# A change to a kernel

A Trainium2 kernel in Tile. Each change is traced through the code before it is run; then its result is given, and at the end why.

## The inputs

From the reference program:

~~~python
D_MODEL = 1024
BATCH = 1
SEQ = 256
DEPTH = 2
N_META = 16
MIX_WIDTH = D_MODEL
HEAD_DIM = 64
SB_WIDTH = MIX_WIDTH // 4
SB_HEADS = SB_WIDTH // HEAD_DIM
SB_BLOCK = 128
DN_WIDTH = MIX_WIDTH // 4
DN_HEADS = DN_WIDTH // HEAD_DIM
DN_CONV = 4
DN_CHUNK = 64
S5_WIDTH = MIX_WIDTH - SB_WIDTH - DN_WIDTH
S5_GROUP = 16
S5_GROUPS = S5_WIDTH // S5_GROUP
S5_STATE = 64
D_FF = ((8 * D_MODEL // 3 + 127) // 128) * 128
IN_SPLITS = (SB_WIDTH, SB_WIDTH, SB_WIDTH, 3 * DN_WIDTH, DN_WIDTH, DN_HEADS, DN_HEADS, S5_WIDTH)
IN_WIDTH = sum(IN_SPLITS)
EPS = 1e-6
kernel_name = 'hymba_sb_deltanet_s5_macaron'
_first_inputs = setup_inputs
_narrow_inputs = setup_inputs
~~~

The reference program's inputs, by name, type and shape:

~~~text
x: float32 [1, 256, 1024]
meta_tokens: float32 [16, 1024]
ffn1_norm: float32 [2, 1024]
ffn1_w_gate: float32 [2, 1024, 2816]
ffn1_w_up: float32 [2, 1024, 2816]
ffn1_w_down: float32 [2, 2816, 1024]
mix_norm: float32 [2, 1024]
w_in: float32 [2, 1024, 2312]
sb_out_norm: float32 [2, 64]
dn_conv_w: float32 [2, 4, 768]
dn_a_log: float32 [2, 4]
dn_dt_bias: float32 [2, 4]
dn_out_norm: float32 [2, 64]
s5_a_re: float32 [2, 32, 64]
s5_a_im: float32 [2, 32, 64]
s5_log_dt: float32 [2, 32]
s5_b_re: float32 [2, 32, 64, 16]
s5_b_im: float32 [2, 32, 64, 16]
s5_c_re: float32 [2, 32, 16, 64]
s5_c_im: float32 [2, 32, 16, 64]
s5_d: float32 [2, 512]
s5_w_glu: float32 [2, 512, 512]
s5_b_glu: float32 [2, 512]
s5_out_norm: float32 [2, 512]
w_out: float32 [2, 1024, 1024]
ffn2_norm: float32 [2, 1024]
ffn2_w_gate: float32 [2, 1024, 2816]
ffn2_w_up: float32 [2, 1024, 2816]
ffn2_w_down: float32 [2, 2816, 1024]
final_norm: float32 [1024]
~~~

## The kernel

This version passes the check below. Parts that the changes do not touch are left out, as marked.

~~~python
import math
from contextlib import ExitStack
from itertools import chain
import concourse.bass as bass
import concourse.tile as tile
from concourse import mybir
from concourse._compat import with_exitstack
F32 = mybir.dt.float32
F32R = mybir.dt.float32r
BF16 = mybir.dt.bfloat16
I32 = mybir.dt.int32
AF = mybir.ActivationFunctionType
ALU = mybir.AluOpType
AX = mybir.AxisListType
PSUM = bass.MemoryType.PSUM
P = 128
NMETA = 16
SEQ = 256
T = NMETA + SEQ
TP = 288
D = 1024
NB = D // P
F = 2816
NF = F // P
INW = 2312
DEPTH = 2
NQ = 16
NCH = T // 4
EPS = 1e-6
MAGIC = 12582912.0
TWO_PI = 6.283185
NEG = -1e30
TOK = ((0, 128), (128, 128), (256, 16))
SA, SB = 1, 1
MIX = "C2 C3 U0 g U1 g g U2 g g g U3 g Q0 p0 p1 Q1 t0 p2 p3 K0 i t1 K1 a a t2 C0 a a i C1 i t3 a a i C4 i a a i C5 l i " \
      "y0 V0 i y1 V1 i y2 Z0 y3 Z1 v r r r r x r r x r n a r r r r a m S4 S6 o S0 S2"
NBUF = (3, 2, 3)
LO_POOL = 5
SET_SILU = "silu_and_others"
SET_LNEXP = "natural_log_exp_and_others"
SET_GELU = "gelu_apprx_tanh_and_others"
def bc(ap, axis, n):
    return ap.unsqueeze(axis).to_broadcast([*ap.shape[:axis], n, *ap.shape[axis:]])
def f32(ap):
    return ap.bitcast(F32)
class Trunk:
    def __init__(self, ctx, tc, a, out):
        self.ctx, self.tc, self.nc, self.a, self.out = ctx, tc, tc.nc, a, out
        pool = lambda n, b, **k: ctx.enter_context(tc.tile_pool(name=n, bufs=b, **k))
# ... lines 50 to 59 left out
    def psum(self, tag, nm):
        return self.ps.tile([P, 512], F32, tag=tag, name=nm, bufs=2)
    def order(self, after, before):
        self.tc.add_manual_dep(
            after, before.name,
            mybir.DependencyInfo(mybir.DependencyClass.NoSync, mybir.DependencyReason.DATA),
            reason="activation tables",
        )
    def phase(self, name):
        if name == self.set:
            return
        self.set = name
        i = self.nc.scalar.preload_act_table_set(name)
        i = getattr(i, "ins", i)
        for p in self.since:
            self.order(i, p)
        if not self.since and self.load_ins is not None:
            self.order(i, self.load_ins)
        self.since = []
        self.load_ins = i
    def act(self, out, in_, func, **k):
        i = self.nc.scalar.activation(out, in_, func, **k)
        i = getattr(i, "ins", i)
        if self.load_ins is not None:
            self.order(i, self.load_ins)
        self.since.append(i)
    def rsqrt(self, out, x, **k):
        self.act(out, x, AF.Ln, **k)
        self.act(out, out, AF.Exp, scale=-0.5)
    def newton(self, r, x, t, n=1, bias=0.0):
        V = self.nc.vector
        V.scalar_tensor_tensor(t, x, n * bias, r, op0=ALU.add, op1=ALU.mult)
        V.scalar_tensor_tensor(t, t, -0.5 / n, r, op0=ALU.mult, op1=ALU.mult)
        i = V.scalar_tensor_tensor(r, t, 1.5, r, op0=ALU.add, op1=ALU.mult)
        self.last_root = getattr(i, "ins", i)
    def weights(self, src, kn, cols, tiles=None):
        nc = self.nc
        n = kn * cols
        view = lambda t: t[:, :n].rearrange("p (k f) -> p k f", k=kn)
        r = self.raw.tile([P, 1088], F32, tag="raw", name="raw")
        for s, c0, c1 in src if isinstance(src, list) else [(src, 0, cols)]:
            nc.sync.dma_start(view(r)[:, :, c0:c1], s.rearrange("(k p) f -> p k f", p=P))
        h, l = tiles or (self.wsp.tile([P, 1088], F32R, tag=f"w{i}", name=f"w{i}", bufs=NBUF["hl".index(i)]) for i in "hl")
        nc.scalar.activation(h[:, :n], r[:, :n], AF.Copy)
        nc.vector.tensor_tensor(l[:, :n], r[:, :n], f32(h[:, :n]), op=ALU.subtract)
        return view(h), view(l)
    def mm3(self, p, wh, wl, xh, xl, first, last):
        mm = self.nc.tensor.matmul
        mm(p, wh, xh, start=first, stop=False)
        mm(p, wh, xl, start=False, stop=False)
        mm(p, wl, xh, start=False, stop=last)
# ... lines 111 to 127 left out
    def project(self, *args):
        g = self.project_g(*args)
        while True:
            try:
                next(g)
            except StopIteration as e:
                return e.value
    def start(self):
        nc, c = self.nc, self.const
        V, G = nc.vector, nc.gpsimd
        with self.tc.tile_pool(name="mk", bufs=1) as t:
            J, I = (t.tile([P, P], I32, name=n) for n in ("mJ0", "mI0"))
            G.iota(J, [[0, P]], base=0, channel_multiplier=1)
            G.iota(I, [[1, P]], base=0, channel_multiplier=0)
            self.ident = c.tile([P, P], F32, name="ident")
            V.tensor_tensor(self.ident, J, I, op=ALU.is_equal)
            self.eps = c.tile([P, 1], F32, name="eps")
            G.memset(self.eps, EPS)
            self.ones = c.tile([P, P], F32, name="ones")
# ... lines 147 to 153 left out
    def masks(self, t):
        nc, c = self.nc, self.const
        V, G, PE = nc.vector, nc.gpsimd, nc.tensor
        mk = lambda nm, sh=[P, P], d=F32: c.tile(sh, d, name=nm)
        tmp = lambda nm, d=F32: t.tile([P, 4, P], d, tag=nm, name=f"mk{nm}")
        it = tmp("VB0", I32)
        J, I, Js, Is = (it[:, i] for i in range(4))
        ft, gt = tmp("VB1"), tmp("CT")
        G.iota(J, [[0, P]], base=0, channel_multiplier=1)
        G.iota(I, [[1, P]], base=0, channel_multiplier=0)
# ... lines 164 to 166 left out
        V.tensor_tensor(self.triI, J, I, op=ALU.is_le)
        V.tensor_tensor(self.sl, J, I, op=ALU.is_gt)
        V.tensor_tensor(self.nsufI, J, I, op=ALU.is_ge)
        V.tensor_scalar(self.nsufI, self.nsufI, -1.0, None, op0=ALU.mult)
        su = ft[:, 0]
        V.tensor_tensor(su, J, I, op=ALU.is_lt)
        EQ = {3: mk("bd3"), 4: ft[:, 1], 5: ft[:, 2], 6: mk("bd6")}
# ... lines 174 to 193 left out
        V.tensor_tensor(self.triBD, self.triI, EQ[5], op=ALU.mult)
        V.tensor_tensor(self.slBD, self.sl, EQ[5], op=ALU.mult)
        yield
        self.negl = mk("negl", [P, P], BF16)
        V.tensor_scalar(self.negl, self.sl, NEG, None, op0=ALU.mult)
# ... lines 199 to 202 left out
        self.TTf = mk("TTf", [P, 8, P])
# ... lines 204 to 210 left out
        G.iota(ii, [[1, NCH]], base=0, channel_multiplier=0)
# ... lines 212 to 216 left out
    def load_gain(self, t):
        g = t.tile([NB, P], F32, name="gain0")
        self.nc.scalar.dma_start(g, self.a["ffn1_norm"][0].rearrange("(b p) -> b p", p=P))
        p = self.psum("c", "pgain")
        self.nc.tensor.transpose(p[:, :NB], g, self.ident[:NB, :NB])
        self.gain1 = self.const.tile([P, NB], F32, name="gain1")
        self.nc.vector.tensor_copy(self.gain1, p[:, :NB])
    def load_params(self, prm):
        nc, a, c = self.nc, self.a, self.const
        q = nc.sync
        row = 0
        at = {}
        for nm, pat in (("ffn1_norm", "l (b p) -> (l b) p"), ("mix_norm", "l (b p) -> (l b) p"),
                        ("ffn2_norm", "l (b p) -> (l b) p"), ("s5_out_norm", "l (b p) -> (l b) p"),
                        ("s5_b_glu", "l (b p) -> (l b) p"), ("dn_conv_w", "l k (b p) -> (l k b) p")):
# ... lines 232 to 236 left out
        for nm in ("dn_out_norm", "sb_out_norm"):
# ... lines 238 to 241 left out
        self.prm = c.tile([P, row], F32, name="prm")
# ... lines 243 to 250 left out
        self.dng = g("dn_out_norm", pat="p (l b) -> p l b", l=DEPTH)
# ... lines 252 to 254 left out
    def finish_params(self, t, sel):
        nc, a, c = self.nc, self.a, self.const
        V, PE = nc.vector, nc.tensor
        r = t.tile([1, 2, DEPTH, 4], F32, name="rowp")
        q = t.tile([4, 2, DEPTH], F32, name="colp")
# ... lines 260 to 267 left out
        gp = c.tile([P, 2, DEPTH, 9], F32, name="gatep")
        pv = p[:, :16].rearrange("p (i l h) -> p i l h", i=2, l=DEPTH)
# ... lines 270 to 275 left out
    def load_x(self):
        nc = self.nc
        self.xT = self.res.tile([P, NB, T], F32, name="xT")
        self.xh = self.res.tile([P, NB, T], F32R, name="xh")
        self.xl = self.res.tile([P, NB, T], F32R, name="xl")
        with self.tc.tile_pool(name="xin", bufs=1, reuse_waits="tile") as xp:
            parts = (("meta_tokens", 0, 0, 16), ("x", 0, 16, 128), ("x", 128, 144, 128))
            ts = {}
            def load(h):
                for i, (src, s0, t0, n) in enumerate(parts):
                    t = xp.tile([P, 512], F32, name=f"xin{i}{h}")
                    s = self.a[src] if src == "meta_tokens" else self.a[src][0]
                    nc.sync.dma_start(t[:n, :], s[s0:s0 + n, 512 * h:512 * h + 512])
                    ts[h, i] = t, t0, n
# ... lines 290 to 299 left out
    def norm_begin(self, name, l):
        self.gt = self.gain[name][:, l]
        self.acc = None
    def split(self, x, b, t0=0):
        g, h = self.gt[:, b:b + 1], self.xh[:, b, t0:]
        self.nc.scalar.activation(h, x, AF.Copy, scale=g)
        self.nc.vector.scalar_tensor_tensor(self.xl[:, b, t0:], x, g, f32(h), op0=ALU.mult, op1=ALU.subtract)
    def square(self, b, late, t0=0, pool=None):
        nc = self.nc
        sq = (pool or self.small).tile([P, T], F32, tag="sq", name="sq", bufs=4 if pool else 2)
        nc.scalar.activation(sq[:, t0:], self.xT[:, b, t0:], AF.Square)
        if self.acc is None:
            self.acc = sq
        else:
            acc = self.small.tile([P, T], F32, tag="acc", name="acc", bufs=2)
            e = nc.vector if late else nc.gpsimd
            e.tensor_tensor(acc[:, t0:], self.acc[:, t0:], sq[:, t0:], op=ALU.add)
            self.acc = acc
    def norm_block(self, b, late, t0=0):
        with self.tc.high_priority(0):
            self.split(self.xT[:, b, t0:], b, t0)
            self.square(b, late, t0)
    def rms(self, acc, n, t0, out, tag="c"):
        PE = self.nc.tensor
        p = self.psum(tag, "pms")
        PE.matmul(p[:, t0:T], self.ones, acc[:, t0:T], start=True, stop=True)
        self.rsqrt(out[:, t0:], p[:, t0:T], scale=1.0 / n, bias=self.eps)
        t = self.small.tile([P, T], F32, tag="nt", name="nt", bufs=1)
        self.newton(out[:, t0:], p[:, t0:T], t[:, t0:], n, EPS)
    def norm_end(self, t0=0):
        if self.acc is None:
            return
        self.R = self.small.tile([P, T], F32, tag="R", name="R", bufs=1)
        with self.tc.high_priority(0):
            self.phase(SET_LNEXP)
            self.rms(self.acc, D, t0, self.R)
            self.acc = None
            self.phase(SET_SILU)
    def ffn(self, which, l, nxt):
        nc, a = self.nc, self.a
        V, G, PE = nc.vector, nc.gpsimd, nc.tensor
# ... lines 341 to 343 left out
        N = T - t0
        self.norm_end(t0)
        R = self.R[:, t0:]
        with ExitStack() as es:
            hp = es.enter_context(self.tc.tile_pool(name="ffn", bufs=1, reuse_waits="tile"))
            hh = hp.tile([P, NF, T], F32R, name="hh")
            hl = hp.tile([P, NF, T], F32R, name="hl")
# ... lines 351 to 355 left out
            for c in range(F // 256):
# ... lines 357 to 359 left out
                for j in range(2):
                    f = c * 2 + j
                    g1 = hp.tile([P, T], F32, tag="g1", name="g1", bufs=2)[:, :N]
# ... lines 363 to 365 left out
                    h = hp.tile([P, T], F32, tag="h", name="h", bufs=2)[:, :N]
# ... lines 367 to 398 left out
    def tokens_out(self, tmp):
        nc = self.nc
        self.gfin = tmp.tile([P, D], F32, name="gfin")
        nc.sync.dma_start(self.gfin, self.a["final_norm"].unsqueeze(0).to_broadcast([P, D]))
        self.xtok = [tmp.tile([P, D], F32, name=f"xtok{i}") for i in range(2)]
        yield
        for half in range(2):
# ... lines 406 to 413 left out
    def down_last(self, wd, hh, hl, tmp):
        nc = self.nc
        V, G, A, PE = nc.vector, nc.gpsimd, nc.scalar, nc.tensor
        self.phase(SET_LNEXP)
        pd = [[self.psum(t, "pd") for _ in range(2)] for t in "ab"]
        def products(f, h, lo, i, es=(0, 1)):
            ts = slice(i * P, i * P + P)
            for e in es:
                for w, x in ((h, hh), (h, hl), (lo, hh)):
                    PE.matmul(pd[i][e], x[:, f, ts], w[:, 0, e * 512:e * 512 + 512],
                              start=f == 0 and w is h and x is hh, stop=f == NF - 1 and w is lo)
# ... lines 425 to 437 left out
        for i in range(2):
            ss = tmp.tile([P, 2], F32, tag="ss", name="ss", bufs=2)
            R, R2, t = (tmp.tile([P, 1], F32, tag=f"f{n}", name=f"f{n}", bufs=2) for n in "rRt")
            x = self.xtok[i]
            for e in range(2):
                es = slice(e * 512, e * 512 + 512)
                V.scalar_tensor_tensor(x[:, es], pd[i][e], 0.5, x[:, es], op0=ALU.mult, op1=ALU.add)
                j = tmp.tile([P, 512], F32, tag="junk", name="junk", bufs=1)
# ... lines 446 to 462 left out
    def exp_acc(self, o, x, shape, nm, pool):
        V = self.nc.vector
        t = lambda n, d=F32: pool.tile(shape, d, tag=f"ea{nm}{n}", name=f"ea{n}", bufs=1)
# ... lines 466 to 468 left out
        V.tensor_scalar(k, k, MAGIC, None, op0=ALU.subtract)
# ... lines 470 to 476 left out
        V.tensor_scalar(k, k, 127.0, 8388608.0, op0=ALU.add, op1=ALU.mult)
        V.tensor_copy(ki, k)
        V.tensor_tensor(o, pl, ki.bitcast(F32), op=ALU.mult)
    def s5_alloc(self):
        c, G = self.const, self.nc.gpsimd
        self.W1 = [c.tile([P, NQ, P], F32, name=f"W1{i}") for i in range(2)]
        self.W2 = [c.tile([P, NQ, 4, 2, 16], F32, name=f"W2{i}") for i in range(2)]
        self.M0 = c.tile([P, NQ, P], F32, name="M0")
        for t in self.W2:
            G.memset(t, 0.0)
        self.cs = c.tile([P, NQ, NCH], F32, name="cs")
        self.sn = c.tile([P, NQ, NCH], F32, name="sn")
        self.dec = c.tile([P, NQ, NCH], F32, name="dec")
        self.quarter = c.tile([P, 1], F32, name="quarter")
        G.memset(self.quarter, 1.5707964)
    def s5_tables(self, l, tmp):
        nc, a = self.nc, self.a
        V, G, PE = nc.vector, nc.gpsimd, nc.tensor
        G.memset(self.M0, 0.0)
        def small(nm):
            return tmp.tile([P, NQ], F32, tag=f"s_{nm}", name=nm, bufs=1)
        def tt(o, x, y, op, e=V):
            e.tensor_tensor(o, x, y, op=op)
            return o
        def frac(o, src, t):
            V.tensor_scalar(t, src, MAGIC, MAGIC, op0=ALU.add, op1=ALU.subtract)
            tt(o, src, t, ALU.subtract)
            V.tensor_scalar(o, o, 0.5, -0.5, op0=ALU.min, op1=ALU.max)
            return o
        pin = tmp.tile([NQ, 3, P], F32, tag="scr", name="pin", bufs=2)
        nc.sync.dma_start(pin[:, 0, :], a["s5_a_re"][l].rearrange("(q g) p -> q (g p)", g=2))
        nc.sync.dma_start(pin[:, 1, :], a["s5_a_im"][l].rearrange("(q g) p -> q (g p)", g=2))
        ld = tmp.tile([NQ, 2], F32, name="ld")
# ... lines 510 to 515 left out
        prm = tmp.tile([P, 3, NQ], F32, name="prm")
# ... lines 517 to 524 left out
        V.tensor_scalar(q4, r, 0.25, None, op0=ALU.add)
# ... lines 526 to 532 left out
        V.tensor_scalar(ex, ex, 1.0, None, op0=ALU.subtract)
# ... lines 534 to 541 left out
        mk = tmp.tile([P, NQ], I32, name="mk")
# ... lines 543 to 545 left out
        V.tensor_scalar(e1, em, 1.0, None, op0=ALU.add)
# ... lines 547 to 549 left out
        pw = tmp.tile([P, 2, 5, NQ], F32, name="pw")
# ... lines 551 to 584 left out
        V.tensor_scalar(q4, r, 4.0, None, op0=ALU.mult)
        frac(r4, q4, t)
        V.tensor_scalar(byrow(r4h), pairs(r4), 6144.0, 6144.0, op0=ALU.add, op1=ALU.subtract)
        tt(byrow(r4l), pairs(r4), byrow(r4h), ALU.subtract)
        scratch = lambda nm, sh: tmp.tile(sh, F32, tag="scr", name=nm, bufs=2)
        br = tmp.tile([P, NQ, 16], F32, tag="Ck0", name="br")
        bi = tmp.tile([P, NQ, 16], F32, tag="Ck1", name="bi")
# ... lines 592 to 594 left out
        def whole(o, src, x, shift=0.0):
            V.tensor_scalar(x, src, shift, MAGIC, op0=ALU.add, op1=ALU.add)
            V.scalar_tensor_tensor(o, x, MAGIC, src, op0=ALU.subtract, op1=ALU.subtract)
# ... lines 598 to 613 left out
        Bb = tmp.tile([P, 2, NQ, 16], F32, name="Bb")
# ... lines 615 to 623 left out
        CT = tmp.tile([P, 2, NQ, 16], F32, tag="CT", name="CT")
# ... lines 625 to 635 left out
        half = [slice(64 * g, 64 * g + 64) for g in range(2)]
        power = lambda o, qs, k0, n: bc(pw[:, o, k0:k0 + n, qs].rearrange("p k q -> p q k"), 3, 16)
        every = slice(0, NQ)
        nai = tmp.tile([P, 5, NQ], F32, name="nai")
# ... lines 640 to 655 left out
        dd = tmp.tile([32, NQ], F32, name="dd")
        with nc.allow_non_contiguous_dma(reason="small parameters"):
            nc.sync.dma_start(dd, a["s5_d"][l].rearrange("(q r) -> r q", r=32))
        VB = [tmp.tile([P, 8, 4, 2, 16], F32, tag=f"VB{o}", name=f"VB{o}") for o in range(2)]
        Ck = [tmp.tile([P, 8, 4, 16], F32, tag=f"Ck{o}", name=f"Ck{o}") for o in range(2)]
        for o in range(2):
            G.memset(VB[o], 0.0)
        for b in range(2):
# ... lines 664 to 683 left out
            for h in range(2):
# ... lines 685 to 690 left out
                Dd = tmp.tile([32, 4, 32], F32, name="Dd", bufs=1)
                V.tensor_tensor(Dd, bc(self.ident[:32, :32], 1, 4), bc(dd[:, hs], 2, 32), op=ALU.mult)
                R0 = tmp.tile([32, 4, P], F32, tag="scr", name="R0", bufs=2)
# ... lines 694 to 702 left out
    def s5_tile(self, nm):
        return self.tmp.tile([P, 2, 4, NCH], F32, tag="s5w", name=nm, bufs=2)
    def s5_inputs(self, u, r):
        tmp, A, PE = self.tmp, self.nc.scalar, self.nc.tensor
        if r == 0:
            self.U = tmp.tile([P, 4, 4, NCH], F32, name="s5U")
            self.S = [tmp.tile([P, 2, 4, NCH], F32, name=f"s5z{i}") for i in range(4)]
            for k in range(4):
                for j in range(4):
                    o = self.U[32 * (3 - j):32 * (3 - j) + 32, k]
                    i = u[32 * k:32 * k + 32, :, j * NCH:j * NCH + NCH]
                    (self.nc.vector.tensor_copy if j % 2 else A.copy)(o, i)
        for o in range(2):
            p = self.psum("b", "pinc")
            for b in range(4):
                PE.matmul(p[:, b * NCH:(b + 1) * NCH], self.W1[o][:, 4 * b + r, :], self.U[:, r, b, :], start=True, stop=True)
            A.copy(self.S[r][:, o], p[:, :T].rearrange("p (b c) -> p b c", b=4))
    def s5_states(self, r):
        V, G = self.nc.vector, self.nc.gpsimd
# ... lines 722 to 725 left out
        V.tensor_tensor(w, z, bc(cs, 1, 2), op=ALU.mult)
        V.tensor_tensor(x[:, 0], z[:, 1], sn, op=ALU.mult)
        V.scalar_tensor_tensor(flat(x[:, 1]), flat(z[:, 0]), -1.0, flat(sn), op0=ALU.mult, op1=ALU.mult)
        V.tensor_tensor(z, w, x, op=ALU.add)
# ... lines 730 to 732 left out
        V.tensor_tensor(w, z, bc(cs, 1, 2), op=ALU.mult)
        V.tensor_tensor(x, z, bc(sn, 1, 2), op=ALU.mult)
# ... lines 735 to 737 left out
    def s5_outputs(self, u, r):
        PE = self.nc.tensor
        p = self.psum("b", "pY")
        for b in range(4):
            q = 4 * b + r
            po = p[:, b * NCH:(b + 1) * NCH]
            PE.matmul(po, self.M0[:, q, :], self.U[:, r, b, :], start=True, stop=False)
            for k in range(2):
                PE.matmul(po, self.W2[k][:, q].rearrange("p k g c -> p (k g c)"), self.S[r][:, k, b], start=False, stop=k == 1)
        for t in range(4):
            o = u[32 * r:32 * r + 32, :, t * NCH:t * NCH + NCH]
            self.act(o, p[32 * t:32 * t + 32, :T].rearrange("p (b c) -> p b c", b=4), AF.Gelu_apprx_tanh)
    def dn_tile(self, sh, nm, b=1):
        return self.tmp.tile(sh, F32, tag="d_" + nm, name=nm, bufs=b)
    def c288(self, nm):
        return self.tmp.tile([P, TP], F32, tag="dc", name=nm, bufs=6)
    def cv(self, nm):
        return self.tmp.tile([P, TP], F32, tag="cv", name=nm, bufs=3)
    def m1024(self, nm):
        return self.tmp.tile([P, 1024], F32, tag="m", name=nm, bufs=1)
    @staticmethod
    def hsl(h):
        return slice(64 * (h % 2), 64 * (h % 2) + 64)
    def dn_products(self, rhs, t, tt, tag):
        V, PE = self.nc.vector, self.nc.tensor
        kn = self.kn
        for par in range(2):
# ... lines 765 to 776 left out
    def dn_gates(self, l, qkv, ba):
        nc, tmp = self.nc, self.tmp
        V, G, A, PE = nc.vector, nc.gpsimd, nc.scalar, nc.tensor
        psum = lambda nm: self.psum("d", nm)
# ... lines 781 to 803 left out
        V.scalar_tensor_tensor(g, x, 0.0, g, op0=ALU.max, op1=ALU.add)
        V.tensor_tensor(g, g, nea, op=ALU.mult)
        self.kn, kb = tl([P, 2, TP], "kn"), tl([P, 2, TP], "kb")
# ... lines 807 to 818 left out
        for par in range(2):
# ... lines 820 to 834 left out
        self.eg, self.egl, self.el = ex[:, 0:9], ex[:, 9:17], ex[:, 17:25]
        self.beg = tl([P, 9], "beg")
# ... lines 837 to 842 left out
        V.tensor_tensor(Et, Et, self.triIc, op=ALU.mult)
# ... lines 844 to 852 left out
        self.kb = kb.rearrange("p b t -> p (b t)")
        yield
    def dn_inverse(self):
        nc = self.nc
        V, G, A, PE = nc.vector, nc.gpsimd, nc.scalar, nc.tensor
        psum = lambda nm: self.psum("d", nm)
        tl, c288, LT, TTf = self.dn_tile, self.c288, self.LT, self.TTf
# ... lines 860 to 867 left out
        V.tensor_tensor(L8, L32, bc(self.m8c, 1, 9), op=ALU.mult)
# ... lines 869 to 894 left out
        for k in range(2):
# ... lines 896 to 899 left out
            X = t9("X32")
# ... lines 901 to 918 left out
        X = t8x32(0)
# ... lines 920 to 927 left out
        py = psum("py2")
# ... lines 929 to 934 left out
        for i, (s, e) in enumerate(pr):
            if i:
                V.tensor_scalar(TTf[s, :, e], py[s, :256].rearrange("p (u i) -> p u i", i=32), -1.0, None, op0=ALU.mult)
            else:
                A.activation(TTf[s, :, e], py[s, :256].rearrange("p (u i) -> p u i", i=32), AF.Copy, scale=-1.0)
        yield
        lo, hi = slice(0, 64), slice(64, 128)
        X = self.m1024("X128")[:, :512].rearrange("p (u i) -> p u i", i=64)
        px = psum("px3")
        for u in range(8):
            PE.matmul(px[hi, u * 32:u * 32 + 32], LT[lo, u, hi], T64[:, u, :], start=True, stop=True)
        A.copy(X[hi, :, 0:32], px[hi, :256].rearrange("p (u i) -> p u i", i=32))
        px = psum("px4")
        for u in range(8):
            PE.matmul(px[hi, u * 32:u * 32 + 32], LT[32:64, u, hi], T32[32:64, u, :], start=True, stop=True)
        V.tensor_copy(X[hi, :, 32:64], px[hi, :256].rearrange("p (u i) -> p u i", i=32))
        yield
        py = psum("py3")
        for u in range(8):
            PE.matmul(py[lo, u * 64:u * 64 + 64], X[hi, u, :], TTf[hi, u, hi], start=True, stop=True)
        pv = py.rearrange("p (u i) -> p u i", i=64)
        V.tensor_scalar(TTf[lo, 0:4, hi], pv[lo, 0:4], -1.0, None, op0=ALU.mult)
        A.activation(TTf[lo, 4:8, hi], pv[lo, 4:8], AF.Copy, scale=-1.0)
        yield
    def dn_rest(self, qkv):
        nc = self.nc
        V, G, A, PE = nc.vector, nc.gpsimd, nc.scalar, nc.tensor
        psum = lambda nm: self.psum("d", nm)
        tl, hsl, kn, TTf = self.dn_tile, self.hsl, self.kn, self.TTf
        bet, eg, egl, el, beg = self.bet, self.eg, self.egl, self.el, self.beg
        quad = [slice(32 * q, 32 * q + 32) for q in range(4)]
        unit = lambda c, h: 4 * (h % 2) + 2 * c + h // 2
        pn = self.psum("b", "pn")
        for b in range(2):
            sq = self.cv("sq")
            A.activation(sq, qkv[:, b, :], AF.Square)
            for c in range(2):
                PE.matmul(pn[:, 4 * c + 2 * b:4 * c + 2 * b + 2], sq[:, c * P:c * P + P], self.bd64[:, 0::64], start=True, stop=True)
            for x in range(2):
                PE.matmul(pn[quad[2 * b + x], 8:9], sq[:, 256:288], self.bd64[:, 64 * x:64 * x + 1], start=True, stop=True)
        self.eq = eq = tl([P, 9], "eq")
        V.tensor_scalar(eq, pn[:, 0:9], EPS, 64 * EPS, op0=ALU.add, op1=ALU.mult)
        qn = qkv[:, 0:2]
        yield
        AT, ATt = self.E, self.Et
        self.dn_products(qn, AT, ATt, "b")
        yield
        vb, kg = [], []
        for c in range(2):
            pv = self.psum("b", "pv")
            for b in range(2):
                PE.transpose(pv[:, b * P:b * P + P], qkv[:, 4 + b, c * P:c * P + P], self.ident)
                PE.transpose(pv[:, 256 + b * P:256 + b * P + P], kn[:, b, c * P:c * P + P], self.ident)
            v, k = tl([P, 4, 64], "vb", 2), tl([P, 4, 64], "kg", 2)
            pvv = pv.rearrange("p (h d) -> p h d", d=64)
            V.tensor_tensor(v, pvv[:, 0:4], bc(bet[:, 4 * c:4 * c + 4], 2, 64), op=ALU.mult)
            V.tensor_tensor(k, pvv[:, 4:8], bc(egl[:, 4 * c:4 * c + 4], 2, 64), op=ALU.mult)
            vb.append(v)
            kg.append(k)
        pv = self.psum("b", "pvt")
        for h in range(4):
            PE.matmul(pv[32 * h:32 * h + 32, 0:64], qkv[hsl(h), 4 + h // 2, 256:288], self.ident[hsl(h), hsl(h)], start=True, stop=True)
        vbt = tl([P, 64], "vbt")
        V.tensor_scalar(vbt, pv[:, 0:64], bet[:, 8:9], None, op0=ALU.mult)
        yield
        qf = qkv.rearrange("p b t -> p (b t)")
        self.o = o = qf[:, 576:1152].rearrange("p (u d) -> p u d", d=64)
        ds = tl([P, 512], "ds")
        v4 = lambda t: t.rearrange("p (h d) -> p h d", d=64)
        S = None
        for c in range(2):
            ts = slice(c * P, c * P + P)
            r = vb[c]
            if c:
                t = r = v4(ds[:, 0:256])
                for par in range(2):
                    pk = psum("pk")
                    hs = hsl(par)
                    for b in range(2):
                        PE.matmul(pk[:, b * 64:b * 64 + 64], kn[hs, b, ts], S[hs, b, :], start=True, stop=True)
                        PE.matmul(pk[:, 128 + b * 64:128 + b * 64 + 64], qn[hs, b, ts], S[hs, b, :], start=True, stop=True)
                    pkv = pk[:, :256].rearrange("p (x h d) -> p x h d", x=2, d=64)
                    s = slice(4 * c + par, 4 * c + 4, 2)
                    V.tensor_tensor(t[:, par::2], pkv[:, 0], bc(beg[:, s], 2, 64), op=ALU.mult)
                    V.tensor_tensor(o[:, s], pkv[:, 1], bc(eg[:, s], 2, 64), op=ALU.mult)
                V.tensor_tensor(r, vb[c], t, op=ALU.add)
                yield
            pv = psum("pvn")
            for h in range(4):
                PE.matmul(pv[:, h * 64:h * 64 + 64], TTf[:, unit(c, h), :], r[:, h, :], start=True, stop=True)
            v = v4(qf[:, 1152:1408] if c else ds[:, 256:512])
            A.copy(v.rearrange("p h d -> p (h d)"), pv[:, :256])
            yield
            pS = psum("pS")
            for h in range(4):
                PE.matmul(pS[hsl(h), (h // 2) * 64:(h // 2) * 64 + 64], kg[c][:, h, :], v[:, h, :], start=True, stop=True)
            for h in range(4):
                PE.matmul(pS[:, 256 + h * 64:256 + h * 64 + 64], AT[:, unit(c, h), :], v[:, h, :], start=True, stop=True)
            Sn = qf[:, 1408 + 128 * c:1536 + 128 * c].rearrange("p (b d) -> p b d", d=64)
            if c == 0:
                A.copy(Sn.rearrange("p b d -> p (b d)"), pS[:, :128])
                A.copy(o[:, 0:4].rearrange("p h d -> p (h d)"), pS[:, 256:])
            else:
                for h in range(4):
                    V.scalar_tensor_tensor(Sn[hsl(h), h // 2, :], S[hsl(h), h // 2, :], el[hsl(h), 4 + h:5 + h],
                                           pS[hsl(h), (h // 2) * 64:(h // 2) * 64 + 64], op0=ALU.mult, op1=ALU.add)
                V.tensor_tensor(o[:, 4:8], o[:, 4:8], pS[:, 256:].rearrange("p (h d) -> p h d", d=64), op=ALU.add)
            S = Sn
            yield
        pk = psum("pkt")
        for h in range(4):
            q = quad[h]
            PE.matmul(pk[q, 0:64], kn[hsl(h), h // 2, 256:288], S[hsl(h), h // 2, :], start=True, stop=True)
            PE.matmul(pk[q, 64:128], qn[hsl(h), h // 2, 256:288], S[hsl(h), h // 2, :], start=True, stop=True)
        r, v = tl([P, 64], "rt2"), tl([P, 64], "vnt")
        V.scalar_tensor_tensor(r, pk[:, 0:64], beg[:, 8:9], vbt, op0=ALU.mult, op1=ALU.add)
        V.tensor_scalar(o[:, 8], pk[:, 64:128], eg[:, 8:9], None, op0=ALU.mult)
        yield
        pv = psum("pvt2")
        for q in quad:
            PE.matmul(pv[q, 0:64], self.TTt[q, :], r[q, :], start=True, stop=True)
        A.copy(v, pv[:, 0:64])
        yield
        for q in quad:
            PE.matmul(pv[q, 64:128], ATt[q, :], v[q, :], start=True, stop=True)
        V.tensor_tensor(o[:, 8], o[:, 8], pv[:, 64:128], op=ALU.add)
        yield
    def dn_norm(self):
        V, A, o = self.nc.vector, self.nc.scalar, self.o
        sq = self.m1024("osq")[:, :576].rearrange("p (u d) -> p u d", d=64)
        A.activation(sq, o, AF.Square)
        R = self.dn_tile([P, 9], "oR")
        V.tensor_reduce(R, sq, axis=AX.X, op=ALU.add)
        V.scalar_tensor_tensor(R, R, 1.0 / 64, self.eq, op0=ALU.mult, op1=ALU.add)
        r, t = self.dn_tile([P, 9], "or"), self.dn_tile([P, 9], "ot")
        self.rsqrt(r, R)
        self.newton(r, R, t)
        V.tensor_tensor(o, o, bc(r, 2, 64), op=ALU.mult)
    def dn_out(self, zg, g, slot):
        nc = self.nc
        V, G, A, PE = nc.vector, nc.gpsimd, nc.scalar, nc.tensor
        o, hsl = self.o, self.hsl
        od = self.dn_tile([P, 2, 64], "od")
        G.tensor_copy(od, bc(o[:, 8], 1, 2))
        for b in range(2):
            po = self.psum("d", "po")
            for c in range(2):
                PE.transpose(po[:, c * P:c * P + P], o[:, 4 * c + 2 * b:4 * c + 2 * b + 2].rearrange("p h d -> p (h d)"), self.ident)
            PE.transpose(po[:, 256:256 + P], od.rearrange("p x d -> p (x d)"), self.ident)
            y = self.c288("dy")[:, :T]
            V.tensor_tensor(y[:, :256], po[:, :256], zg[:, b, :256], op=ALU.mult)
            for h in (2 * b, 2 * b + 1):
                V.tensor_tensor(y[hsl(h), 256:T], po[hsl(h), 256 + 32 * h:256 + 32 * h + 16], zg[hsl(h), b, 256:T], op=ALU.mult)
            A.activation(self.xh[:, slot + b, :], y, AF.Copy, scale=g)
            V.scalar_tensor_tensor(self.xl[:, slot + b, :], y, g, f32(self.xh[:, slot + b, :]), op0=ALU.mult, op1=ALU.subtract)
    def sb(self, l, q, k, v, slot):
        nc, tmp = self.nc, self.tmp
        V, G, A, PE = nc.vector, nc.gpsimd, nc.scalar, nc.tensor
        psum = lambda nm: self.psum("c", nm)
        flat = lambda t: t.rearrange("p q m -> p (q m)")
        wf, ef = flat(self.W1[0]), flat(self.W1[1])
        vt = [t.rearrange("p (h d) -> p h d", d=64) for t in (wf[:, 1728:1984], ef[:, 1728:1984], tmp.tile([P, 256], F32, name="vt"))]
        def values():
            for c, (t0, n) in enumerate(TOK):
                pv = psum("pvs")
                for b in range(2):
                    PE.transpose(pv[:n, b * P:b * P + P], v[:, b, t0:t0 + n], self.ident)
                A.copy(vt[c][:n], pv[:n, :256].rearrange("p (h d) -> p h d", d=64))
        self.sb_values = values
        W = [wf[:, h * 432:h * 432 + 432] for h in range(4)]
        Z = {}
        skip = dict(skip_group_check=True)
        def scores(h):
            hs, b = slice(64 * (h % 2), 64 * (h % 2) + 64), h // 2
            pz = psum("pz")
            PE.matmul(pz[:, 0:272], k[hs, b, 0:128], q[hs, b, 0:272], start=True, stop=False, **skip)
            PE.matmul(pz[:, 272:416], k[hs, b, 128:256], q[hs, b, 128:272], start=False, stop=True, **skip)
            for c0, n in ((0, P), (272, P), (416, 16)):
                PE.matmul(pz[:, c0:c0 + n], self.identb, self.negs[:, :n], start=False, stop=True, **skip)
            PE.matmul(pz[:16, 416:432], k[hs, b, 256:272], q[hs, b, 256:272], start=False, stop=True, **skip)
            e = ef[:, (h % 4) * 432:(h % 4) * 432 + 432]
            self.act(e, pz[:, :432], AF.Abs)
# ... lines 1117 to 1120 left out
        def weights(h):
            pz, e = Z[h]
            PE.matmul(pz[:, 0:432], self.nsufI, e, start=False, stop=False, **skip)
            PE.matmul(pz[:, 128:272], self.nones, e[:, 272:416], start=False, stop=False, **skip)
            PE.matmul(pz[:, 256:432].rearrange("p (x i) -> p x i", i=16)[:, 0::9], self.nones, bc(e[:, 416:432], 1, 2), start=False, stop=True, **skip)
            self.act(W[h], pz[:, :432], AF.Exp)
        def outputs(b):
            po = self.psum("d", "pob")
            for h in (2 * b, 2 * b + 1):
                p = po[64 * (h % 2):64 * (h % 2) + 64]
                PE.matmul(p[:, 0:272], vt[0][:, h, :], W[h][:, 0:272], start=True, stop=False)
                PE.matmul(p[:, 128:272], vt[1][:, h, :], W[h][:, 272:416], start=False, stop=False)
                PE.matmul(p[:, 256:272], vt[2][:16, h, :], W[h][:16, 416:432], start=False, stop=True)
            r, y = self.cv("sbr")[:, :T], self.cv("sby")[:, :T]
# ... lines 1135 to 1147 left out
    def glu(self, l, gy):
        nc = self.nc
        V, G, A = nc.vector, nc.gpsimd, nc.scalar
# ... lines 1151 to 1182 left out
        yield
    def unit(self, src, cols, tags="a"):
        ps = [self.psum(t, "proj") for t in tags]
        h, l = self.weights(src, NB, cols)
        for j, p in enumerate(ps):
            w = min(P, cols - j * P)
            for k in range(NB):
                self.mm3(p[:w, :T], h[:, k, j * P:j * P + w], l[:, k, j * P:j * P + w],
                         self.xh[:, k, :], self.xl[:, k, :], k == 0, k == NB - 1)
        return ps
    def mixer(self, l, nxt):
        nc, a = self.nc, self.a
        V, G, A, PE = nc.vector, nc.gpsimd, nc.scalar, nc.tensor
# ... lines 1196 to 1198 left out
        R = self.R
        with ExitStack() as es:
            self.tmp = tmp = es.enter_context(self.tc.tile_pool(name="mix", bufs=1, reuse_waits="tile"))
            qkv = tmp.tile([P, 6, TP], F32, name="qkv")
            G.memset(qkv[:, :, T:], 0.0)
            ba = tmp.tile([8, TP], F32, name="ba")
# ... lines 1205 to 1220 left out
            u = tmp.tile([P, 4, T], F32, name="s5u")
            zr = tmp.tile([P, 2, T], F32, name="pz")
            q, k, v = (tmp.tile([P, 2, T], F32, name=f"p{n}") for n in "qkv")
            def s5_in(b):
                p, = self.unit(w_in[:, 1800 + b * P:1800 + b * P + P], P, "ba"[b % 2])
                i = lambda t: t.rearrange("p (c j) -> p c j", j=4)
                V.tensor_tensor(u[:, b, :].rearrange("p (j c) -> p c j", j=4), i(p[:, :T]), i(R), op=ALU.mult)
            def proj(c0, dst, b):
                p, = self.unit(w_in[:, c0 + b * P:c0 + b * P + P], P)
                V.scalar_tensor_tensor(dst[:, b, :], p[:, :T], 0.125 if c0 == 0 else 1.0, R, op0=ALU.mult, op1=ALU.mult)
            def do_z(b):
                proj(1536, zr, b)
                t = self.cv("zt")[:, :T]
                self.act(t, zr[:, b, :], AF.Tanh, scale=0.5)
                V.scalar_tensor_tensor(zr[:, b, :], t, 1.0, zr[:, b, :], op0=ALU.add, op1=ALU.mult)
            def silu():
                self.phase(SET_SILU)
                for b in (0, 4):
                    self.act(qkv[:, b:b + 2, :T], qkv[:, b:b + 2, :T], AF.Silu)
                self.phase(SET_GELU)
            def norms():
                self.phase(SET_LNEXP)
            rows = dict(S=((4, 5, 6, 7),), Y=((0, 1), (2, 3)))
            def w_out_part(x, d0, tag):
                ks = rows[x]
                lo = min(k for g in ks for k in g)
                n = sum(len(g) for g in ks)
                ps = [self.psum(tag[i % len(tag)], "proj") for i in range(2)]
                h, w = self.weights(w_out[lo * P:(lo + n) * P, d0 * P:d0 * P + 256], n, 256)
                for g in ks:
                    for j in range(2):
                        js = slice(j * P, j * P + P)
                        for k in g:
                            self.mm3(ps[j][:, :T - t0], h[:, k - lo, js], w[:, k - lo, js],
                                     self.xh[:, k, t0:], self.xl[:, k, t0:], k == ks[0][0], k == ks[-1][-1])
                for j in range(2):
                    x_, p = self.xT[:, d0 + j, t0:], ps[j][:, :T - t0]
                    if x == "S":
                        y = self.cv("sy")[:, :T - t0]
                        V.tensor_tensor(y, p, self.R5[:, t0:], op=ALU.mult)
                        p = y
                    V.tensor_tensor(x_, p, x_, op=ALU.add)
            chains = dict(g=self.dn_gates(l, qkv, ba), i=self.dn_inverse(), r=self.dn_rest(qkv),
                          a=self.sb(l, q, k, v, 0), x=self.glu(l, u))
            steps = dict(C=conv, U=s5_in, Q=lambda b: proj(0, q, b), K=lambda b: proj(256, k, b), V=lambda b: proj(512, v, b),
                         Z=do_z, p=lambda r: self.s5_inputs(u, r), t=self.s5_states, y=lambda r: self.s5_outputs(u, r),
                         l=silu, v=lambda: self.sb_values(), n=norms, S=lambda d0: w_out_part("S", d0, "ab"[d0 // 2 % 2]),
                         o=lambda: (self.dn_norm(), self.dn_out(zr, self.dng[:, l], 2)),
                         m=lambda: self.rms(self.acc, 4 * 512, 0, self.R5, "b"))
            for x in MIX.split():
                if x in chains:
                    next(chains[x], None)
                else:
                    steps[x[0]](*(int(n) for n in x[1:]))
            assert all(next(c, 0) == 0 for c in chains.values())
# ... lines 1276 to 1281 left out
    def run(self):
        self.phase(SET_LNEXP)
        self.start()
        for l in range(DEPTH):
            last = l == DEPTH - 1
            self.ffn("ffn1", l, ("mix_norm", l))
            self.mixer(l, ("ffn2_norm", l))
            self.ffn("ffn2", l, None if last else ("ffn1_norm", l + 1))
_INS = ['x', 'meta_tokens', 'ffn1_norm', 'ffn1_w_gate', 'ffn1_w_up', 'ffn1_w_down', 'mix_norm', 'w_in',
        'sb_out_norm', 'dn_conv_w', 'dn_a_log', 'dn_dt_bias', 'dn_out_norm', 's5_a_re', 's5_a_im', 's5_log_dt',
        's5_b_re', 's5_b_im', 's5_c_re', 's5_c_im', 's5_d', 's5_w_glu', 's5_b_glu', 's5_out_norm', 'w_out',
        'ffn2_norm', 'ffn2_w_gate', 'ffn2_w_up', 'ffn2_w_down', 'final_norm']
_OUTS = [((1, SEQ, D), 'float32')]
@with_exitstack
def trunk_kernel(ctx: ExitStack, tc: tile.TileContext, args, out):
    Trunk(ctx, tc, args, out).run()
def kernel(**inputs):
# ... lines 1299 to 1302 left out
    from concourse.bass_utils import run_bass_kernel_spmd as _run
    nc = _bacc.Bacc("TRN2", target_bir_lowering=False, num_devices=1)
    arrays, args = {}, {}
    for name in _INS:
        a = _np.ascontiguousarray(inputs[name])
        arrays[f"in_{name}_dram"] = a
        args[name] = nc.dram_tensor(f"in_{name}_dram", a.shape, _mybir.dt.from_np(a.dtype), kind="ExternalInput").ap()
    shape, dtype = _OUTS[0]
    out = nc.dram_tensor("out_0_dram", shape, _mybir.dt.from_np(_np.dtype(dtype)), kind="ExternalOutput").ap()
# ... lines 1312 to 1316 left out
~~~

## The check

Each version is built for the chip and then run in the instruction-level simulator with its race detector on. The run must end, and the outputs must be finite and agree with the reference within bounds. A version can fail by a data race, a semaphore race, a deadlock, NaN or inf, wrong values, a read of memory that it has not written, or a refusal by the build. The simulator fills memory that was never written with NaN and refuses most reads of bytes that still belong to an earlier tile. Tile gives a tile its slot at its first write; tiles of one tag take their slots in the order in which the code first writes them, while other ready work may be reordered; a deadlock over slots is found when the kernel is built.

## Change 1, to the kernel above

~~~diff
--- before.py
+++ after.py
@@ -33,7 +33,7 @@
 TOK = ((0, 128), (128, 128), (256, 16))
 SA, SB = 1, 1
 MIX = "C2 C3 U0 g U1 g g U2 g g g U3 g Q0 p0 p1 Q1 t0 p2 p3 K0 i t1 K1 a a t2 C0 a a i C1 i t3 a a i C4 i a a i C5 l i " \
-      "y0 V0 i y1 V1 i y2 Z0 y3 Z1 v r r r r x r r x r n a r r r r a m S4 S6 o S0 S2"
+      "y0 V0 i y1 V1 i y2 Z0 y3 Z1 v r r r r x r x r n a r r r r a m S4 S6 o S0 S2"
 NBUF = (3, 2, 3)
 LO_POOL = 5
 SET_SILU = "silu_and_others"
@@ -991,39 +991,46 @@
             V.tensor_tensor(k, pvv[:, 4:8], bc(egl[:, 4 * c:4 * c + 4], 2, 64), op=ALU.mult)
             vb.append(v)
             kg.append(k)
+            if c:
+                kw = self.kb[:, :256].rearrange("p (h d) -> p h d", d=64)
+                V.tensor_tensor(kw, pvv[:, 4:8], bc(beg[:, 4:8], 2, 64), op=ALU.mult)
         pv = self.psum("b", "pvt")
         for h in range(4):
             PE.matmul(pv[32 * h:32 * h + 32, 0:64], qkv[hsl(h), 4 + h // 2, 256:288], self.ident[hsl(h), hsl(h)], start=True, stop=True)
         vbt = tl([P, 64], "vbt")
         V.tensor_scalar(vbt, pv[:, 0:64], bet[:, 8:9], None, op0=ALU.mult)
+        pw = self.psum("b", "pwt")
+        for h in range(4):
+            PE.matmul(pw[hsl(h), (h // 2) * P:(h // 2) * P + P], kw[:, h, :], TTf[:, unit(1, h), :], start=True, stop=True)
+        Wt = self.kb[:, 256:512].rearrange("p (b i) -> p b i", b=2)
+        A.copy(Wt.rearrange("p b i -> p (b i)"), pw[:, :256])
         yield
         qf = qkv.rearrange("p b t -> p (b t)")
         self.o = o = qf[:, 576:1152].rearrange("p (u d) -> p u d", d=64)
         ds = tl([P, 512], "ds")
+        skip = dict(skip_group_check=True)
         v4 = lambda t: t.rearrange("p (h d) -> p h d", d=64)
         S = None
         for c in range(2):
             ts = slice(c * P, c * P + P)
-            r = vb[c]
             if c:
-                t = r = v4(ds[:, 0:256])
-                for par in range(2):
-                    pk = psum("pk")
-                    hs = hsl(par)
-                    for b in range(2):
-                        PE.matmul(pk[:, b * 64:b * 64 + 64], kn[hs, b, ts], S[hs, b, :], start=True, stop=True)
-                        PE.matmul(pk[:, 128 + b * 64:128 + b * 64 + 64], qn[hs, b, ts], S[hs, b, :], start=True, stop=True)
-                    pkv = pk[:, :256].rearrange("p (x h d) -> p x h d", x=2, d=64)
-                    s = slice(4 * c + par, 4 * c + 4, 2)
-                    V.tensor_tensor(t[:, par::2], pkv[:, 0], bc(beg[:, s], 2, 64), op=ALU.mult)
-                    V.tensor_tensor(o[:, s], pkv[:, 1], bc(eg[:, s], 2, 64), op=ALU.mult)
-                V.tensor_tensor(r, vb[c], t, op=ALU.add)
-                yield
-            pv = psum("pvn")
-            for h in range(4):
-                PE.matmul(pv[:, h * 64:h * 64 + 64], TTf[:, unit(c, h), :], r[:, h, :], start=True, stop=True)
+                pv = pv1
+                for h in range(4):
+                    PE.matmul(pv[:, h * 64:h * 64 + 64], Wt[hsl(h), h // 2, :], S[hsl(h), h // 2, :], start=False, stop=h == 3, **skip)
+            else:
+                pv = psum("pvn")
+                for h in range(4):
+                    PE.matmul(pv[:, h * 64:h * 64 + 64], TTf[:, unit(c, h), :], vb[c][:, h, :], start=True, stop=True)
             v = v4(qf[:, 1152:1408] if c else ds[:, 256:512])
             A.copy(v.rearrange("p h d -> p (h d)"), pv[:, :256])
+            if c:
+                pk = psum("pk")
+                for h in range(4):
+                    PE.matmul(pk[:, h * 64:h * 64 + 64], qn[hsl(h), h // 2, ts], S[hsl(h), h // 2, :], start=True, stop=True)
+                V.tensor_tensor(o[:, 4:8], pk[:, :256].rearrange("p (h d) -> p h d", d=64), bc(eg[:, 4:8], 2, 64), op=ALU.mult)
+                Sd = ds[:, 0:128].rearrange("p (b d) -> p b d", d=64)
+                for par in range(2):
+                    V.tensor_tensor(Sd[hsl(par)], S[hsl(par)], bc(el[hsl(par), 4 + par:8:2], 2, 64), op=ALU.mult)
             yield
             pS = psum("pS")
             for h in range(4):
@@ -1035,11 +1042,13 @@
                 A.copy(Sn.rearrange("p b d -> p (b d)"), pS[:, :128])
                 A.copy(o[:, 0:4].rearrange("p h d -> p (h d)"), pS[:, 256:])
             else:
-                for h in range(4):
-                    V.scalar_tensor_tensor(Sn[hsl(h), h // 2, :], S[hsl(h), h // 2, :], el[hsl(h), 4 + h:5 + h],
-                                           pS[hsl(h), (h // 2) * 64:(h // 2) * 64 + 64], op0=ALU.mult, op1=ALU.add)
+                V.tensor_tensor(Sn, Sd, pS[:, :128].rearrange("p (b d) -> p b d", d=64), op=ALU.add)
                 V.tensor_tensor(o[:, 4:8], o[:, 4:8], pS[:, 256:].rearrange("p (h d) -> p h d", d=64), op=ALU.add)
             S = Sn
+            if c == 0:
+                pv1 = self.psum("c", "pvn1")
+                for h in range(4):
+                    PE.matmul(pv1[:, h * 64:h * 64 + 64], TTf[:, unit(1, h), :], vb[1][:, h, :], start=h == 0, stop=False, **skip)
             yield
         pk = psum("pkt")
         for h in range(4):
@@ -1049,6 +1058,7 @@
         r, v = tl([P, 64], "rt2"), tl([P, 64], "vnt")
         V.scalar_tensor_tensor(r, pk[:, 0:64], beg[:, 8:9], vbt, op0=ALU.mult, op1=ALU.add)
         V.tensor_scalar(o[:, 8], pk[:, 64:128], eg[:, 8:9], None, op0=ALU.mult)
+        self.dn_norm(0, 8)
         yield
         pv = psum("pvt2")
         for q in quad:
@@ -1059,23 +1069,31 @@
             PE.matmul(pv[q, 64:128], ATt[q, :], v[q, :], start=True, stop=True)
         V.tensor_tensor(o[:, 8], o[:, 8], pv[:, 64:128], op=ALU.add)
         yield
-    def dn_norm(self):
+    def dn_norm(self, lo, hi):
         V, A, o = self.nc.vector, self.nc.scalar, self.o
-        sq = self.m1024("osq")[:, :576].rearrange("p (u d) -> p u d", d=64)
-        A.activation(sq, o, AF.Square)
-        R = self.dn_tile([P, 9], "oR")
-        V.tensor_reduce(R, sq, axis=AX.X, op=ALU.add)
-        V.scalar_tensor_tensor(R, R, 1.0 / 64, self.eq, op0=ALU.mult, op1=ALU.add)
-        r, t = self.dn_tile([P, 9], "or"), self.dn_tile([P, 9], "ot")
+        n = hi - lo
+        if lo == 0:
+            self.osq = self.m1024("osq")[:, :576].rearrange("p (u d) -> p u d", d=64)
+            self.oR, self.rr, self.ot = (self.dn_tile([P, 9], nm) for nm in ("oR", "or", "ot"))
+        sq, (R, r, t) = self.osq, (x[:, lo:hi] for x in (self.oR, self.rr, self.ot))
+        if n == 1:
+            A.activation(sq[:, lo], o[:, lo], AF.Square, accum_out=R)
+        else:
+            A.activation(sq[:, lo:hi], o[:, lo:hi], AF.Square)
+            V.tensor_reduce(R, sq[:, lo:hi], axis=AX.X, op=ALU.add)
+        V.scalar_tensor_tensor(R, R, 1.0 / 64, self.eq[:, lo:hi], op0=ALU.mult, op1=ALU.add)
         self.rsqrt(r, R)
         self.newton(r, R, t)
-        V.tensor_tensor(o, o, bc(r, 2, 64), op=ALU.mult)
+        if n == 1:
+            self.od = self.dn_tile([P, 2, 64], "od")
+            V.tensor_scalar(self.od, bc(o[:, 8], 1, 2), r, None, op0=ALU.mult)
+        else:
+            V.tensor_tensor(o[:, lo:hi], o[:, lo:hi], bc(r, 2, 64), op=ALU.mult)
     def dn_out(self, zg, g, slot):
         nc = self.nc
         V, G, A, PE = nc.vector, nc.gpsimd, nc.scalar, nc.tensor
         o, hsl = self.o, self.hsl
-        od = self.dn_tile([P, 2, 64], "od")
-        G.tensor_copy(od, bc(o[:, 8], 1, 2))
+        od = self.od
         for b in range(2):
             po = self.psum("d", "po")
             for c in range(2):
@@ -1265,7 +1283,7 @@
             steps = dict(C=conv, U=s5_in, Q=lambda b: proj(0, q, b), K=lambda b: proj(256, k, b), V=lambda b: proj(512, v, b),
                          Z=do_z, p=lambda r: self.s5_inputs(u, r), t=self.s5_states, y=lambda r: self.s5_outputs(u, r),
                          l=silu, v=lambda: self.sb_values(), n=norms, S=lambda d0: w_out_part("S", d0, "ab"[d0 // 2 % 2]),
-                         o=lambda: (self.dn_norm(), self.dn_out(zr, self.dng[:, l], 2)),
+                         o=lambda: (self.dn_norm(8, 9), self.dn_out(zr, self.dng[:, l], 2)),
                          m=lambda: self.rms(self.acc, 4 * 512, 0, self.R5, "b"))
             for x in MIX.split():
                 if x in chains:
~~~

### Trace

1. Hunks in order.
- `MIX`: one `r` is dropped after the first `x`.
- `dn_rest`, transposes: new `kw` in `self.kb[:, :256]`. New PSUM tile `pw` (tag "b") and its copy `Wt` in `self.kb[:, 256:512]`.
- Chunk loop: the `par` loop with two `pk` tiles and one `yield` is removed. Chunk 1 accumulates into `pv1`. New are one `pk` tile (tag "d") and `Sd` in `ds[:, 0:128]`.
- State update: `Sn = Sd + pS`. `pv1` (tag "c") is opened at the end of chunk 0.
- `self.dn_norm(0, 8)` is added after the `pkt` step.
- `dn_norm(lo, hi)` is split, with `accum_out` for one column, and `od` is written there. `dn_out` takes `self.od`.
- Step `o` calls `dn_norm(8, 9)`.

2. Do the `r` counts fit? The old code has yields at: eq, products, transposes, c0 `pvn`, c0 `pS`, c1 `r`, c1 `pvn`, c1 `pS`, `pkt`, `pvt2`, last. That is 11, and the old string has 4+2+1+4 = 11. The new code has 10 yields, and the new string has 4+1+1+4 = 10. The closing `assert` still finds the chain exhausted.
Mapping: r3 does the transposes, `pw` and `Wt`. r4 does c0 `pvn`. Then come `x`, r5 (c0 `pS`, `pv1` opened), `x`, r6 (`pv1` finished, `pk`), `n a`, r7 (c1 `pS`), r8 (`pkt` and `dn_norm(0, 8)`). The `rsqrt` in r8 follows `n`, which selects `SET_LNEXP`.

3. `self.kb` is the flat view of `tl([P, 2, TP], "kb")`, 576 columns, and the writes reach column 512. `kw` is written at c = 1 before `pw` reads it, and `Wt` is copied in r3 before r6 reads it. Other users of `self.kb` lie in left-out lines of `dn_gates`, `dn_inverse` and `dn_products`. No printed line reads it after r3.

4. Arithmetic. The old chunk 1 computes `TTf^T (vb + beg * (kn^T S))`. New `pw[d, i] = sum_t kw[t, d] TTf[t, i]` with `kw = beg * k`, and `Wt^T S` is the second term. Head h sits at partitions `hsl(h)` and block `h // 2`: h = 0 gives partitions 0–63, columns 0–127, and h = 3 gives partitions 64–127, columns 128–255. `Wt[hsl(h), h // 2, :]` reads the same place. For `el[hsl(par), 4 + par:8:2]`, par 0 gives columns 4 and 6, par 1 gives 5 and 7. These match the old `4 + h` for h = 2b + par.

5. The `pw` matmuls read `kw[:, h, :]` and `TTf` on all 128 partitions, so they use one row tile and two column halves. Each has `start=True, stop=True` and nothing accumulates.

6. Written-bits of `pv1`. The matmul with h = 0 has `start=True` and 128 output partitions, so it clears the whole bank. Heads 1–3 have `start=False`, find columns 64–255 clear, overwrite them and set the bits. The r6 matmuls then add. The Trainium skill, PSUM — Partial Sum Buffer, gives this idiom for groups on disjoint columns. The bank belongs to `pv1` while the tile is live. Whether the `x` step between r5 and r6 takes tag "c" slots is in left-out lines of `glu`.

7. Do the r6 matmuls into `pv1` stay on one row tile? The line is `PE.matmul(pv[:, h * 64:h * 64 + 64], Wt[hsl(h), h // 2, :], S[hsl(h), h // 2, :], ...)`.
- h = 0: operands on partitions 0–63, output partitions 0–127, columns 0–63.
- h = 1: operands on partitions 64–127, output partitions 0–127, columns 64–127.
- h = 2: partitions 0–63, columns 128–191.
- h = 3: partitions 64–127, columns 192–255.

The Trainium skill, TensorE: Matmul & The Clock Gate, says the row tile follows the operands' start partition and that matmuls on distinct row groups run concurrently. Rows alternate 0, 64, 0, 64, and all four write one bank on all four quadrants.

8. What orders them? They are consecutive TensorE instructions on disjoint columns, with no data dependence and no other engine's instruction between them, so they have queue order only. The Trainium skill, PSUM — Partial Sum Buffer, says different row tiles may not access the same bank at once, that software must synchronise them, and that two such writes of one tiling mode into one bank × quadrant raise the collision error. `skip_group_check` concerns accumulation groups by its name and adds no wait in the printed code. The removed block avoided this case: `pk = psum("pk")` stood inside `for par in range(2)`, one tile per row half. This is a PSUM bank conflict at h = 0 against h = 1.

9. Does the passing code contradict this? `pvt` and `pkt` also alternate `hsl(h)` in one bank, but each head writes its own quadrant (`pv[32 * h:32 * h + 32]`, `pk[q, ...]`). No two of those writes share a bank × quadrant, unlike step 7.

10. The new `pk` line `PE.matmul(pk[:, h * 64:h * 64 + 64], qn[hsl(h), h // 2, ts], S[hsl(h), h // 2, :], ...)` has the same shape: rows 0, 64, 0, 64 into one tag "d" bank over partitions 0–127. It is a second conflict of the same kind in the same step.

11. `qn` is `qf[:, 0:576]` and `o` is `qf[:, 576:1152]`, so they are disjoint. `o[:, 4:8]` is written from `pk` before r7 adds to it. `Sd` takes `ds[:, 0:128]`, clear of the c0 `v` at 256:512, and both halves are written before `Sn` reads it. The inputs `S[hsl(par)]` and `el[hsl(par)]` start on the same partition.

12. `dn_norm(0, 8)` reads `o[:, 0:8]`, which is complete after r7, and `eq[:, 0:8]`. It does not touch `o[:, 8]`. `dn_norm(8, 9)` reuses `osq`, `oR`, `rr` and `ot` at column 8. `accum_out=R` fills `R`, and `od` is written from `o[:, 8]` times `r` before `dn_out`. `osq` (tag "m", one slot) now lives from r8 to `o`. Other "m" users in that span would be in left-out lines.

13. Forecast. The arithmetic, the yield count and the written-bits close. The faults found are the unordered row-tile writes into one bank, first in `pv1` at r6 of layer 0 and then in `pk`. Both arise on every schedule, since nothing separates the pairs. A slot or builder refusal from left-out lines is possible but not shown. The expected first failure is a PSUM bank conflict reported as a data race.

Verdict before the run: it fails with a data race (chance of passing: 17 in 100).

### Result

The version failed with a data race.

~~~text
PsumBankConflict: PSUM bank conflict (core 0): PE WRITE(pvn1_4530) and the earlier PE WRITE(pvn1_4530) both use PSUM bank 1, partitions 0-31, and nothing orders them: the earlier instruction is PE instruction #2629 and engine PE is only synchronized with PE instructions through #2603. PSUM collision: two Tensor Engine matmuls from different row tiles (stationary operands at SBUF partitions 0 and 64, tiling mode 64x128) write the same PSUM bank quadrant (partitions 0-127 and 0-127) without ordering. The PE array runs different row tiles of one tiling mode concurrently; on trn2 this is NRT error 1004 (PSUM_COLLISION) at 4 or more fp32 columns per matmul and silently wrong sums at 1-2 columns.
Prior Instruction I-4589 :  PE Matmult wait:S[Activation_49]>=320 out=[dt.float32@pvn1_4530_set:[[512, 128], [1, 64]]] in=[dt.float32@qkv_3075_set+1408:[[1728, 64], [1, 64]], dt.float32@kb_3276_set+256:[[576, 64], [1, 128]]] start_tensor_calc=False stop_tensor_calc=False tile_size=(64, 128) tile_position=(0, 0) 
Current Instruction I-4590 :  PE Matmult out=[dt.float32@pvn1_4530_set+64:[[512, 128], [1, 64]]] in=[dt.float32@qkv_3075_set+112000:[[1728, 64], [1, 64]], dt.float32@kb_3276_set+37120:[[576, 64], [1, 128]]] start_tensor_calc=False stop_tensor_calc=False tile_size=(64, 128) tile_position=(64, 0) 
~~~

## Trying a fix

Steps 7 and 8 found it: I-4589 is h = 0 at tile_position (0, 0), I-4590 is h = 1 at (64, 0), both in pvn1_4530, bank 1. Step 10's `pk` repeats it. A zero-filled block-diagonal state gives both products 128-row operands, without another PSUM tile.

~~~diff
--- before.py
+++ after.py
@@ -1005,4 +1005,7 @@
         Wt = self.kb[:, 256:512].rearrange("p (b i) -> p b i", b=2)
         A.copy(Wt.rearrange("p b i -> p (b i)"), pw[:, :256])
+        Sb = self.kb[:, :256]
+        Sv = Sb.rearrange("p (b x d) -> p b x d", b=2, x=2)
+        G.memset(Sb, 0.0)
         yield
         qf = qkv.rearrange("p b t -> p (b t)")
@@ -1016,6 +1019,6 @@
             if c:
                 pv = pv1
-                for h in range(4):
-                    PE.matmul(pv[:, h * 64:h * 64 + 64], Wt[hsl(h), h // 2, :], S[hsl(h), h // 2, :], start=False, stop=h == 3, **skip)
+                for b in range(2):
+                    PE.matmul(pv[:, b * P:b * P + P], Wt[:, b, :], Sb[:, b * P:b * P + P], start=False, stop=b == 1, **skip)
             else:
                 pv = psum("pvn")
@@ -1026,6 +1029,6 @@
             if c:
                 pk = psum("pk")
-                for h in range(4):
-                    PE.matmul(pk[:, h * 64:h * 64 + 64], qn[hsl(h), h // 2, ts], S[hsl(h), h // 2, :], start=True, stop=True)
+                for b in range(2):
+                    PE.matmul(pk[:, b * P:b * P + P], qn[:, b, ts], Sb[:, b * P:b * P + P], start=True, stop=True)
                 V.tensor_tensor(o[:, 4:8], pk[:, :256].rearrange("p (h d) -> p h d", d=64), bc(eg[:, 4:8], 2, 64), op=ALU.mult)
                 Sd = ds[:, 0:128].rearrange("p (b d) -> p b d", d=64)
@@ -1040,4 +1043,6 @@
             Sn = qf[:, 1408 + 128 * c:1536 + 128 * c].rearrange("p (b d) -> p b d", d=64)
             if c == 0:
+                for par in range(2):
+                    A.copy(Sv[hsl(par), :, par, :], pS[hsl(par), :128].rearrange("p (b d) -> p b d", d=64))
                 A.copy(Sn.rearrange("p b d -> p (b d)"), pS[:, :128])
                 A.copy(o[:, 0:4].rearrange("p h d -> p (h d)"), pS[:, 256:])
~~~

Every chunk 1 product from the state now contracts over all 128 rows, so no two row tiles share its bank; the zero blocks keep heads apart. Columns 0-255 of `self.kb` are already overwritten by `kw` and dead after `pw`, and no slot is added. Remaining risks are a later fault hidden by the first one, such as a left-out reader of `osq`'s slot or of `self.kb`, and the tolerance. Passing is more likely than not. Chance of passing: 80 in 100.

The patched version passed the check.

The pass bears out the cause, and the fault is cured: both chunk 1 products now use operands on all 128 partitions. The patched version was not run on a chip. The patch adds one `memset` and two copies for each mixer, and half of the multiplications in these products now meet zeros. The `pk` half was never tested alone. The printed lines show no other place to mend.

## Why change 1 failed

The deciding rule, cited in step 8 and repeated in the message, is that TensorE writes from different row tiles of one tiling mode into one bank × quadrant need synchronisation by software, even on disjoint columns. Queue order does not supply it. Before the change, `pk = psum("pk")` inside the `par` loop gave each row half its own tile, and `pvn` used operands on all 128 partitions. A chip would be harmed: each of these matmuls writes 64 columns, above the size at which the message gives the collision error.

The trace in hindsight. Steps 7 and 8 decided it. Two sentences are false as worded, though neither changes the verdict. Step 3 says that no printed line reads `self.kb` after r3, but r6 reads `Wt` there. Step 9 says that no two writes share a bank × quadrant, but in `pkt` the two matmuls of one head do, from the same row tile.

Step 10's second conflict in `pk` was not reached by the failing run, and the patch changes those lines too. Steps 3, 6 and 12 left open what the left-out lines do with `self.kb`, tag "c" and tag "m". The failing version was built and simulated, which settles the slot and refusal doubts. The patched version keeps `kw`, `Wt`, the single `pv1` and the split `dn_norm`, and its pass settles the arithmetic and those uses in the simulator.

To carry over. When a change puts several matmuls into one PSUM tile, list each matmul's operand start partition and output quadrants. Matmuls from different row tiles of one tiling mode must not write the same bank × quadrant unordered, even on disjoint columns; separate PSUM tiles, a wait or an explicit drain, or full-height operands with zero blocks each cure it.
